# A change to a kernel

A Trainium2 kernel in Tile. Each change is traced through the code before it is run; then its result is given, and at the end why.

## The inputs

From the reference program:

~~~python
D_MODEL = 1024
BATCH = 1
SEQ = 512
DEPTH = 2
CONV_CH = 512
N_HEADS = 8
HEAD_DIM = 64
ATTN_CH = N_HEADS * HEAD_DIM
D_MIX = CONV_CH + ATTN_CH
D_IN = 2 * CONV_CH + 3 * ATTN_CH
CONV_K = 31
GRID_W = 64
WIN_R = 8
WIN_C = 16
Q_CB = 16
N_CB = GRID_W // Q_CB
BAND_C = Q_CB + WIN_C
D_FF = 2816
N_EXPERTS = 8
TOP_K = 2
D_FF_EXPERT = 3584
MOE_BLK = 128
N_DENSE = (DEPTH + 1) // 2
N_MOE = DEPTH // 2
D_PLE = 256
LN_EPS = 1e-5
DEEPNORM_ALPHA = (2.0 * DEPTH) ** 0.25
DEEPNORM_BETA = (8.0 * DEPTH) ** -0.25
kernel_name = "hybrid_conformer_natten_moe_deepnorm_encoder"
_drawn_inputs = setup_inputs
def setup_inputs(seed: int = 0) -> dict:
    key = jax.random.key(seed)
    ks = jax.random.split(key, 32)
    f32 = jnp.float32
    nrm = lambda k, shape, s: jax.random.normal(k, shape, f32) * s
    gain = lambda k, shape: 1.0 + 0.02 * jax.random.normal(k, shape, f32)
    return {
        "x": jax.random.normal(ks[0], (BATCH, SEQ, D_MODEL), f32),
        "p": jax.random.normal(ks[1], (DEPTH, BATCH, SEQ, D_PLE), f32),
        "ln_in_g": gain(ks[2], (D_MODEL,)),
        "ln_in_b": nrm(ks[3], (D_MODEL,), 0.02),
        "w_in": nrm(ks[4], (DEPTH, D_MODEL, D_IN), D_MODEL ** -0.5),
        "b_in": nrm(ks[5], (DEPTH, D_IN), 0.02),
        "conv_w": nrm(ks[6], (DEPTH, CONV_K, CONV_CH), CONV_K ** -0.5),
        "conv_b": nrm(ks[7], (DEPTH, CONV_CH), 0.02),
        "conv_ln_g": gain(ks[8], (DEPTH, CONV_CH)),
        "conv_ln_b": nrm(ks[9], (DEPTH, CONV_CH), 0.02),
        "rpb": nrm(ks[10], (DEPTH, N_HEADS, 2 * WIN_R - 1, 2 * WIN_C - 1), 0.02),
        "w_out": nrm(ks[11], (DEPTH, D_MIX, D_MODEL), D_MIX ** -0.5 * DEEPNORM_BETA),
        "b_out": nrm(ks[12], (DEPTH, D_MODEL), 0.02),
        "ln1_g": gain(ks[13], (DEPTH, D_MODEL)),
        "ln1_b": nrm(ks[14], (DEPTH, D_MODEL), 0.02),
        "ffn_w1": nrm(ks[15], (N_DENSE, D_MODEL, D_FF), D_MODEL ** -0.5),
        "ffn_w3": nrm(ks[16], (N_DENSE, D_MODEL, D_FF), D_MODEL ** -0.5),
        "ffn_w2": nrm(ks[17], (N_DENSE, D_FF, D_MODEL), D_FF ** -0.5 * DEEPNORM_BETA),
        "w_router": nrm(ks[18], (N_MOE, D_MODEL, N_EXPERTS), D_MODEL ** -0.5),
        "moe_w1": nrm(ks[19], (N_MOE, N_EXPERTS, D_MODEL, D_FF_EXPERT), D_MODEL ** -0.5),
        "moe_w3": nrm(ks[20], (N_MOE, N_EXPERTS, D_MODEL, D_FF_EXPERT), D_MODEL ** -0.5),
        "moe_w2": nrm(ks[21], (N_MOE, N_EXPERTS, D_FF_EXPERT, D_MODEL), D_FF_EXPERT ** -0.5 * DEEPNORM_BETA),
        "ple_w": nrm(ks[22], (DEPTH, D_PLE, D_MODEL), D_PLE ** -0.5 * DEEPNORM_BETA),
        "ple_gate_w": nrm(ks[23], (DEPTH, D_MODEL, D_MODEL), D_MODEL ** -0.5),
        "ple_gate_b": nrm(ks[24], (DEPTH, D_MODEL), 0.02),
        "ln2_g": gain(ks[25], (DEPTH, D_MODEL)),
        "ln2_b": nrm(ks[26], (DEPTH, D_MODEL), 0.02),
    }
def setup_inputs(seed=0):
    import zlib
    import numpy as np
    out = dict(_drawn_inputs(seed))
    spreads = {}
    factors = {'b_in': 6.306,
     'conv_b': 4.451,
     'conv_ln_g': 4.884,
     'conv_ln_b': 6.48,
     'rpb': 52.245,
     'ple_gate_b': 24.908,
     'b_out': 3.021}
    for name, (base, spread) in spreads.items():
        noise = np.random.default_rng([zlib.crc32(name.encode()), seed]).standard_normal(out[name].shape)
        drawn = base * np.exp(spread * noise) if base else spread * noise
        out[name] = __import__('jax').numpy.asarray(drawn.astype(out[name].dtype))
    for name, factor in factors.items():
        out[name] = (out[name] * factor).astype(out[name].dtype)
    return out
~~~

## The kernel

This version passes the check below. Parts that the changes do not touch are left out, as marked.

~~~python
from contextlib import ExitStack
import numpy as np
import concourse.bass as bass
import concourse.tile as tile
from concourse import mybir
from concourse._compat import with_exitstack
from concourse.masks import make_identity
F32 = mybir.dt.float32
F32R = mybir.dt.float32r
F16 = mybir.dt.float16
I32 = mybir.dt.int32
U32 = mybir.dt.uint32
AF = mybir.ActivationFunctionType
OP = mybir.AluOpType
# ... lines 15 to 17 left out
P = 128
T = 512
TB = T // P
D = 1024
KD = D // P
DEPTH = 2
CH = 512
CB = CH // P
NH = 8
KW = 31
# ... lines 28 to 31 left out
NCB = GW // QC
# ... lines 33 to 36 left out
NE = 8
FE = 3584
EPS = 1e-5
ALPHA = (2.0 * DEPTH) ** 0.25
NEG = -1.0e30
C_BIN, C_CW, C_CB, C_CG, C_CLB, C_L1G, C_L1B, C_L2G, C_L2B, C_N = 0, 20, 144, 148, 152, 156, 164, 172, 180, 188
# ... lines 43 to 45 left out
def encoder_kernel(ctx: ExitStack, tc: tile.TileContext, A: dict, out: bass.AP, dbg=None):
# ... lines 47 to 49 left out
    const = ctx.enter_context(tc.tile_pool(name="const", bufs=1))
    small = ctx.enter_context(tc.tile_pool(name="small", bufs=4))
    res = ctx.enter_context(tc.tile_pool(name="res", bufs=1))
# ... lines 53 to 55 left out
    def mm_tile(shape=None):
        return psum.tile(shape or [P, 512], F32, tag="mm", name="mm", bufs=6)
    def tp_tile(shape=None):
        return psum.tile(shape or [P, 4, P], F32, tag="tp", name="tp", bufs=2)
    R = [res.tile([P, D], F32, name=f"R{t}") for t in range(TB)]
    for tb in range(TB):
        nc.sync.dma_start(R[tb], A["x"][0, tb * P:(tb + 1) * P, :])
    cols = const.tile([P, DEPTH * C_N + 16], F32, name="cols")
# ... lines 64 to 70 left out
    def col(i, base, k=0):
        c = i * C_N + base + k
        return cols[:, c:c + 1]
    def bcast_row(dst, row):
        n = row.shape[-1]
        nc.sync.dma_start(dst, bass.AP(tensor=row.tensor, offset=row.offset, ap=[[0, P], [1, n]]))
    def split(hi, lo, src, eng=None):
        nc.scalar.activation(hi, src, AF.Copy)
        (eng or nc.vector).tensor_tensor(lo, src, hi.bitcast(F32), op=OP.subtract)
    def mm3(o, lh, ll, rh, rl, start, stop):
        nc.tensor.matmul(o, lhsT=lh, rhs=rh, start=start, stop=False)
        nc.tensor.matmul(o, lhsT=lh, rhs=rl, start=False, stop=False)
        nc.tensor.matmul(o, lhsT=ll, rhs=rh, start=False, stop=stop)
    dense = ExitStack()
    whl = dense.enter_context(tc.tile_pool(name="whl", bufs=3))
    tpool = dense.enter_context(tc.tile_pool(name="tpool", bufs=4))
    def unit():
        return tpool.tile([P, 2, 4, T], F32R, tag="T", name="T")
    def kslice(w, r0, nk, c0, n):
        return w[r0:r0 + nk * P, c0:c0 + n].rearrange("(k p) c -> p k c", p=P)
    class Stream:
        def __init__(self):
            self.specs, self.ready = [], []
        def add(self, a, b, *pieces):
            self.specs.append((a, b, pieces))
        def issue(self, eng=None):
            if not self.specs:
                return
            a, b, pieces = self.specs.pop(0)
            raw = wraw.tile([P, 2048], F32, tag="raw", name="raw")[:, :a * b].rearrange("p (a b) -> p a b", b=b)
            n = b // len(pieces)
            for q, src in enumerate(pieces):
                nc.sync.dma_start(raw[:, :, q * n:(q + 1) * n], src)
            hi = whl.tile([P, 2048], F32R, tag="hi", name="hi")[:, :a * b].rearrange("p (a b) -> p a b", b=b)
            lo = whl.tile([P, 2048], F32R, tag="lo", name="lo")[:, :a * b].rearrange("p (a b) -> p a b", b=b)
            split(hi, lo, raw, eng)
            self.ready.append((hi, lo))
        def next(self):
            return self.ready.pop(0)
    st = Stream()
    FG = ((0, 8), (8, 8), (16, 6))
    for i in range(DEPTH):
        w = A["w_in"][i]
        for h in range(2):
            st.add(4, 512, kslice(w, h * 512, 4, 2048, 512))
        for c in range(4):
            st.add(KD, 256, kslice(w, 0, KD, c * P, P), kslice(w, 0, KD, CH + c * P, P))
            st.add(KD, 256, kslice(w, 0, KD, 1024 + c * P, P), kslice(w, 0, KD, 1536 + c * P, P))
        for ch in range(2):
            for r0 in (512, 0):
                st.add(4, 512, kslice(A["w_out"][i], r0, 4, ch * 512, 512))
        for ch in range(2):
            for h in range(2):
                st.add(4, 512, kslice(A["ple_gate_w"][i], h * 512, 4, ch * 512, 512))
        if i % 2 == 0:
            for f0, nf in FG:
                for f in range(f0, f0 + nf):
                    st.add(KD, 256, kslice(A["ffn_w1"][0], 0, KD, f * P, P), kslice(A["ffn_w3"][0], 0, KD, f * P, P))
                for ch in range(2):
# ... lines 130 to 140 stand in the diff
                nc.vector.bn_stats(s6[:, h], x[:, h * 512:(h + 1) * 512])
            mv = small.tile([P, 2], F32, name="mv")
            nc.vector.bn_aggr(mv, s6)
            ve = small.tile([P, 1], F32, name="ve")
            nc.vector.tensor_scalar(ve, mv[:, 1:2], EPS, None, op0=OP.add)
            rs = small.tile([P, 1], F32, name="rs")
# ... lines 147 to 190 stand in the diff
        for k in range(nk):
            mm3(ps, uh[:, k0 + k, ts], ul[:, k0 + k, ts], w[0][:, k], w[1][:, k], start and k == 0, stop and k == nk - 1)
# ... lines 193 to 199 stand in the diff
            for tb in range(TB):
                if h == 0 and tb == TB - 1 and middle is not None:
                    middle()
                tok_block(pss[tb], tb, hT[h], 0, 4, w, h == 0, h == 1)
# ... lines 204 to 210 stand in the diff
            ap = es.enter_context(tc.tile_pool(name=f"attn{i}", bufs=1))
            vd = dram.tile([T, CH], F32, name=f"vd{i}")
            vb = ap.tile([P, CH], F32, name="vb", tag="u", bufs=3)
            bcast_row(vb, A["b_in"][i, 2048:2560])
            for tb in range(TB):
                vt = ap.tile([P, CH], F32, name="vt", tag="w2k", bufs=4)
                nc.vector.tensor_tensor(vt, vps[tb], vb, op=OP.add)
                nc.sync.dma_start(vd[tb * P:(tb + 1) * P, :], vt)
# ... lines 219 to 224 stand in the diff
            ma_h, ma_l = mixa[:, 0], mixa[:, 1]
            def load_v(hp):
                v = ap.tile([P, NCB, 2, P], F32, name="v", bufs=2)
                for j in range(NCB):
                    for ih in range(2):
                        src = vd[:, :].rearrange("(r c) n -> r c n", c=GW)[ih * 4:ih * 4 + 4, BAND0[j]:BAND0[j] + BAND, hp * P:(hp + 1) * P]
                        nc.sync.dma_start(v[:, j, ih], src)
                vb_hp[hp] = v
            class Tile:
                pass
            def load_bias(t):
                t.E = ap.tile([P, 2, 256], F32, name="E", bufs=2)
                nc.sync.dma_start(t.E, A["bias"][i, t.hp, t.j])
            def stage_a(t):
                q, k = qk[t.hp]
                kv = k.rearrange("p (r c) -> p r c", c=GW)
                ss = mm_tile([P, 2, 256])
                t.S = ap.tile([P, 2, 256], F32, name="S", bufs=3)
                mx = small.tile([P, 2], F32, name="mx")
                sm = small.tile([P, 2], F32, name="sm")
                for s in range(2):
                    hs = slice(s * 64, (s + 1) * 64)
                    nc.tensor.matmul(ss[:, s], lhsT=q[hs, t.j * P:(t.j + 1) * P],
                                     rhs=kv[hs, :, BAND0[t.j]:BAND0[t.j] + BAND], start=True, stop=True)
                    nc.vector.tensor_tensor_reduce(out=t.S[:, s], in0=ss[:, s], in1=t.E[:, s], scale=1.0, scalar=-3.0e38,
                                                   op0=OP.add, op1=OP.max, accum_out=mx[:, s:s + 1])
                nm = small.tile([P, 2], F32, name="nm")
                nc.vector.tensor_scalar(nm, mx, -1.0, None, op0=OP.mult)
                for s in range(2):
                    nc.scalar.activation(t.S[:, s], t.S[:, s], AF.Exp, bias=nm[:, s:s + 1], accum_out=sm[:, s:s + 1])
                t.sm = sm
            def stage_b(t):
                pt = tp_tile()
                for s in range(2):
                    for ih in range(2):
                        nc.tensor.transpose(pt[:, 2 * s + ih], t.S[:, s, ih * P:(ih + 1) * P], ident)
                t.pT = ap.tile([P, 4, P], F32, name="pT", bufs=2)
                nc.scalar.activation(t.pT, pt, AF.Copy)
                t.rc = small.tile([P, 2], F32, name="rc")
                nc.vector.reciprocal(t.rc, t.sm)
            def stage_c(t):
                po = mm_tile([P, 2, 64])
                for s in range(2):
                    for ih in range(2):
                        nc.tensor.matmul(po[:, s], lhsT=t.pT[:, 2 * s + ih], rhs=vb_hp[t.hp][:, t.j, ih, s * 64:(s + 1) * 64],
                                         start=ih == 0, stop=ih == 1)
                t.o = ap.tile([P, 2, 64], F32, name="o", bufs=2)
                nc.vector.tensor_tensor(t.o, po, t.rc[:, :, None].to_broadcast([P, 2, 64]), op=OP.mult)
            def stage_d(t):
                pt = tp_tile([P, P])
                nc.tensor.transpose(pt, t.o.rearrange("p a b -> p (a b)"), ident)
                pv = pt.rearrange("p (r c) -> p r c", c=QC)
                mh = ma_h[:, t.hp].rearrange("p (r c) -> p r c", c=GW)[:, :, t.j * QC:(t.j + 1) * QC]
                ml = ma_l[:, t.hp].rearrange("p (r c) -> p r c", c=GW)[:, :, t.j * QC:(t.j + 1) * QC]
                nc.scalar.activation(mh, pv, AF.Copy)
                nc.vector.tensor_tensor(ml, pv, mh.bitcast(F32), op=OP.subtract)
            def slot(main=None, light=False):
                for t in list(pipe):
                    t.age += 1
                    if t.age == 2:
                        stage_b(t)
                    elif t.age == 3:
                        stage_c(t)
# ... lines 288 to 294 stand in the diff
                    if taps_p:
                        taps_p.pop(0)()
                if main is not None:
                    main()
                if ready:
                    t = ready.pop(0)
                    stage_a(t)
                    pipe.append(t)
                    t.age = 0
                    if ready:
                        load_bias(ready[0])
            def hblock(w, c0, evac):
                o = mm_tile()
                def half(h):
                    def f():
                        th, tl = hT[h][:, 0], hT[h][:, 1]
                        for q in range(4):
                            k = 4 * h + q
                            mm3(o, w[0][:, k, c0:c0 + P], w[1][:, k, c0:c0 + P], th[:, q], tl[:, q], k == 0, k == KD - 1)
# ... lines 314 to 316 left out
                for h in range(2):
                    slot(half(h), light=c0 == 0)
            def glu(cb):
                w = st.next()
                st.issue(nc.gpsimd)
                at = ap.tile([P, T], F32, name="at", tag="w2k", bufs=4)
                tg = ap.tile([P, T], F32, name="tg", tag="w2k", bufs=4)
                u = ap.tile([P, T + 30], F32, name="u", tag="u", bufs=3)
                nc.gpsimd.memset(u[:, :15], 0.0)
                nc.gpsimd.memset(u[:, T + 15:], 0.0)
                hblock(w, 0, lambda o: nc.scalar.activation(at, o, AF.Identity, scale=0.5, bias=hbias[:, cb:cb + 1]))
                hblock(w, P, lambda o: nc.scalar.activation(tg, o, AF.Tanh, scale=0.5, bias=hbias[:, 4 + cb:5 + cb]))
                nc.vector.scalar_tensor_tensor(out=u[:, 15:T + 15], in0=tg, scalar=1.0, in1=at, op0=OP.add, op1=OP.mult)
                y = acc[cb]
                cw = lambda t: col(i, C_CW, cb * KW + t)
# ... lines 332 to 344 stand in the diff
                w = st.next()
                st.issue(nc.gpsimd if hp < 3 else None)
                load_v(hp)
                q = ap.tile([P, T], F32, name="q", bufs=1)
                k = ap.tile([P, T], F32, name="k", bufs=1)
                hblock(w, 0, lambda o: nc.vector.tensor_scalar(
                    q.rearrange("p (j r c) -> p r j c", r=ROWS, c=QC), o.rearrange("p (r j c) -> p r j c", r=ROWS, c=QC),
                    col(i, C_BIN, 8 + hp), 0.125, op0=OP.add, op1=OP.mult))
                hblock(w, P, lambda o: nc.scalar.activation(k, o, AF.Identity, bias=col(i, C_BIN, 12 + hp)))
                qk[hp] = (q, k)
                for j in range(NCB):
# ... lines 356 to 359 left out
                    ready.append(t)
# ... lines 361 to 363 left out
            wo = [st.next()]
            pso = [[None] * TB, [None] * TB]
            def part(ch, tbs, hps):
                def f():
                    for tb in tbs:
                        if pso[ch][tb] is None:
                            pso[ch][tb] = mm_tile()
                        ts = slice(tb * P, (tb + 1) * P)
                        for hp in hps:
                            mm3(pso[ch][tb], ma_h[:, hp, ts], ma_l[:, hp, ts], wo[ch][0][:, hp], wo[ch][1][:, hp], hp == 0, False)
                return f
            for hp in range(3):
                slot(part(0, (0, 1), (hp,)))
            while ready or pipe:
# ... lines 378 to 383 stand in the diff
            for cb in range(CB):
                nc.tensor.matmul(pm, lhsT=onesm, rhs=acc[cb], start=cb == 0, stop=cb == CB - 1)
            pvr = tp_tile([P, 4])
            sqs = []
            for cb in range(CB):
                nc.vector.tensor_tensor(acc[cb], acc[cb], pm, op=OP.subtract)
                sq = ap.tile([P, T], F32, name="sq", tag="w2k", bufs=4)
                nc.scalar.activation(sq, acc[cb], AF.Square)
                sqs.append(sq)
            part(0, (0, 1), (3,))()
            part(0, (2, 3), (0,))()
            for tb in range(TB):
                for cb in range(CB):
                    nc.tensor.matmul(pvr[:, tb:tb + 1], lhsT=sqs[cb][:, tb * P:(tb + 1) * P], rhs=onesm[:, :1],
                                     start=cb == 0, stop=cb == CB - 1)
            ve = small.tile([P, 4], F32, name="ve4")
            nc.vector.tensor_scalar(ve, pvr, EPS, None, op0=OP.add)
            rs = small.tile([P, 4], F32, name="rs4")
            nc.gpsimd.tensor_tensor(rs, ve, neghalf, op=OP.pow)
            part(0, (2,), (1, 2, 3))()
            pr = tp_tile([P, T])
            for tb in range(TB):
                nc.tensor.matmul(pr[:, tb * P:(tb + 1) * P], lhsT=rs[:, tb:tb + 1].to_broadcast([P, P]), rhs=ident,
                                 start=True, stop=True)
            st.issue()
            wc = st.next()
            part(0, (3,), (1, 2, 3))()
            for cb in range(CB):
                nc.vector.tensor_tensor(acc[cb], acc[cb], pr, op=OP.mult)
                nc.scalar.activation(acc[cb], acc[cb], AF.Silu, scale=col(i, C_CG, cb), bias=col(i, C_CLB, cb))
# ... lines 414 to 418 left out
            for tb in range(TB):
                tok_block(pso[0][tb], tb, mixc, 0, 4, wc, False, True)
                add_res(0, tb, pso[0][tb])
            wc = st.next()
# ... lines 423 to 428 left out
    def add_res(ch, tb, ps):
        x = R[tb][:, ch * 512:(ch + 1) * 512]
        nc.vector.tensor_tensor(x, x, ps, op=OP.add)
    class Ple:
        def __init__(self, work, i, hT):
            self.work, self.i, self.hT = work, i, hT
            pr = work.tile([P, TB, DPLE], F32, name="pr", tag="w4k", bufs=2)
            nc.sync.dma_start(pr, A["p"][i, 0].rearrange("(t p) c -> p t c", p=P))
            self.u = work.tile([P, 2, 4, T], F32R, name="U", tag="U", bufs=1)
            self.pT, self.wp = self.u[:, :, 0:2], self.u[:, :, 2:4]
            for k in range(2):
                pt = tp_tile()
                for tb in range(TB):
                    nc.tensor.transpose(pt[:, tb], pr[:, tb, k * P:(k + 1) * P], ident)
                v = pt.rearrange("p a b -> p (a b)")
                nc.scalar.activation(self.pT[:, 0, k], v, AF.Copy)
                nc.vector.tensor_tensor(self.pT[:, 1, k], v, self.pT[:, 0, k].bitcast(F32), op=OP.subtract)
            self.gb = work.tile([P, D], F32, name="gb", tag="bo", bufs=1)
            bcast_row(self.gb, A["ple_gate_b"][i])
        def half(self, ch):
# ... lines 449 to 467 stand in the diff
            gs = [unit() for _ in range((nf + 3) // 4)]
            for f in range(f0, f0 + nf):
                w = st.next()
                ps = []
                for s in range(2):
                    o = mm_tile()
                    for k in range(KD):
                        th, tl = hT[k // 4][:, 0], hT[k // 4][:, 1]
                        mm3(o, w[0][:, k, s * P:(s + 1) * P], w[1][:, k, s * P:(s + 1) * P], th[:, k % 4], tl[:, k % 4], k == 0, k == KD - 1)
                    ps.append(o)
                    if s == 0:
                        st.issue()
                gu = gs[(f - f0) // 4]
                gh, gl = gu[:, 0, (f - f0) % 4], gu[:, 1, (f - f0) % 4]
                s1 = work.tile([P, T], F32, name="s1", tag="w2k", bufs=3)
                nc.scalar.activation(s1, ps[0], AF.Silu)
                nc.vector.tensor_tensor(s1, s1, ps[1], op=OP.mult)
                nc.scalar.activation(gh, s1, AF.Copy)
                nc.vector.tensor_tensor(gl, s1, gh.bitcast(F32), op=OP.subtract)
            for ch in range(2):
                if f0 == 16 and ch == 1:
                    break
                pss = [mm_tile() for _ in range(TB)]
                nchunk = (nf + 3) // 4
                for c in range(nchunk):
                    w = st.next()
                    for tb in range(TB):
                        tok_block(pss[tb], tb, gs[c], 0, min(4, nf - 4 * c), w, c == 0, c == nchunk - 1)
                        if tb == 0:
                            st.issue()
                for tb in range(TB):
                    add_res(ch, tb, pss[tb])
        w = pair_chunks()
        def block(tb):
            ps = mm_tile()
# ... lines 503 to 509 stand in the diff
            nc.sync.dma_start(out[tb * P:(tb + 1) * P, :], R[tb])
    NV = dbg.get("NV", (0, 128, 192, 256, 384, 512))
    iota8 = const.tile([P, NE], F32, name="iota8")
    nc.gpsimd.iota(iota8, pattern=[[1, NE]], base=0, channel_multiplier=0, allow_small_or_imprecise_dtypes=True)
    before = const.tile([P, P], F32, name="before")
    nc.gpsimd.memset(before, 1.0)
    nc.gpsimd.affine_select(out=before, in_=before, pattern=[[1, P]], compare_op=OP.is_gt, fill=0.0, base=0, channel_multiplier=-1)
    ones = const.tile([P, P], F32, name="ones")
    nc.vector.memset(ones, 1.0)
    slot = const.tile([P, TB, NE], F32, name="slot")
    gate = const.tile([P, TB, 2], F32, name="gate")
    dest = const.tile([P, TB, 2], I32, name="dest")
    arm = const.tile([P, NE], I32, name="arm")
    first = const.tile([P, NE], I32, name="first")
    hdram = dram.tile([T, D], F32, name="hdram")
    ydram = dram.tile([3 * T, D], F32, name="ydram")
    def route(rt, hT):
        wr = const.tile([P, KD, NE], F32, name="wr")
        nc.scalar.dma_start(wr.rearrange("p k e -> p (k e)"), A["router"])
        sels, ohs, poss = [], [], []
        for tb in range(TB):
            lg = mm_tile([P, NE])
            ts = slice(tb * P, (tb + 1) * P)
            for k in range(KD):
                for s in range(2):
                    nc.tensor.matmul(lg, lhsT=hT[k // 4][:, s, k % 4, ts].bitcast(F32), rhs=wr[:, k], start=k == 0 and s == 0,
                                     stop=k == KD - 1 and s == 1)
            ls = rt.tile([P, NE], F32, name="ls", bufs=2)
            nc.vector.tensor_copy(ls, lg)
            v8 = rt.tile([P, 8], F32, name="v8", bufs=2)
            nc.vector.max(v8, ls)
            i8 = rt.tile([P, 8], U32, name="i8", bufs=2)
            nc.vector.max_index(i8, v8, ls)
            f8 = rt.tile([P, 8], F32, name="f8", bufs=2)
            nc.vector.tensor_copy(f8, i8)
            oh = const.tile([P, 2, NE], F32, name=f"oh{tb}")
            for s in range(2):
                nc.vector.tensor_scalar(oh[:, s], iota8, f8[:, s:s + 1], None, op0=OP.is_equal)
            sel = const.tile([P, NE], F32, name=f"sel{tb}")
            nc.vector.tensor_tensor(sel, oh[:, 0], oh[:, 1], op=OP.add)
            ed = rt.tile([P, 2], F32, name="ed", bufs=2)
            nc.vector.tensor_scalar(ed, v8[:, 0:2], v8[:, 0:1], None, op0=OP.subtract)
            es = rt.tile([P, 1], F32, name="es", bufs=2)
            nc.scalar.activation(ed, ed, AF.Exp, accum_out=es)
            er = rt.tile([P, 1], F32, name="er", bufs=2)
            nc.vector.reciprocal(er, es)
            nc.vector.tensor_scalar(gate[:, tb], ed, er, None, op0=OP.mult)
            sels.append(sel)
            ohs.append(oh)
        for tb in range(TB):
            pp = mm_tile([P, NE])
            for b in range(tb + 1):
                nc.tensor.matmul(pp, lhsT=before if b == tb else ones, rhs=sels[b], start=b == 0, stop=b == tb)
            pos = rt.tile([P, NE], F32, name="pos", bufs=4)
            nc.vector.tensor_scalar(pos, pp, 1.0, None, op0=OP.add)
            nc.vector.tensor_tensor(slot[:, tb], pos, sels[tb], op=OP.mult)
            nc.vector.tensor_scalar(slot[:, tb], slot[:, tb], -1.0, None, op0=OP.add)
            poss.append(pos)
        pc = mm_tile([P, NE])
        for b in range(TB):
            nc.tensor.matmul(pc, lhsT=ones, rhs=sels[b], start=b == 0, stop=b == TB - 1)
        cnt = rt.tile([P, NE], F32, name="cnt")
        nc.vector.tensor_copy(cnt, pc)
        af = rt.tile([P, NE], F32, name="af")
        nc.vector.tensor_scalar(af, cnt, float(NV[0]), None, op0=OP.is_gt)
        for n in NV[1:-1]:
            nc.vector.scalar_tensor_tensor(out=af, in0=cnt, scalar=float(n), in1=af, op0=OP.is_gt, op1=OP.add)
        nc.vector.tensor_copy(arm, af)
        start = rt.tile([P, NE], F32, name="start")
        nc.vector.memset(start[:, 0:1], 0.0)
        for e in range(1, NE):
            nc.vector.tensor_tensor(start[:, e:e + 1], start[:, e - 1:e], cnt[:, e - 1:e], op=OP.add)
        nc.vector.tensor_copy(first, start)
        for tb in range(TB):
# ... lines 584 to 591 left out
    def moe(mo):
        WS, XS = 1024.0, 16.0
        h16 = mo.tile([P, 2, TB, D], F16, name="h16")
        for q in range(2):
            raw = wraw.tile([P, 2048], F32, tag="raw", name="raw").rearrange("p (a b) -> p a b", b=D)
            nc.sync.dma_start(raw, hdram[q * 256:(q + 1) * 256, :].rearrange("(a p) d -> p a d", p=P))
            hi, lo = h16[:, 0, 2 * q:2 * q + 2], h16[:, 1, 2 * q:2 * q + 2]
# ... lines 599 to 601 left out
        nc.gpsimd.iota(iota, pattern=[[1, T]], base=0, channel_multiplier=0, allow_small_or_imprecise_dtypes=True)
        def mload(a, src):
            raw = wraw.tile([P, 2048], F32, tag="raw", name="raw")[:, :a * 256].rearrange("p (a b) -> p a b", b=256)
            nc.sync.dma_start(raw, src)
            hi = mo.tile([P, 2048], F16, tag="whi", name="whi", bufs=4)[:, :a * 256].rearrange("p (a b) -> p a b", b=256)
            lo = mo.tile([P, 2048], F16, tag="wlo", name="wlo", bufs=4)[:, :a * 256].rearrange("p (a b) -> p a b", b=256)
# ... lines 608 to 610 left out
        def expert(e, n, row):
            w1, w3, w2 = A["moe_w1"][0, e], A["moe_w3"][0, e], A["moe_w2"][0, e]
            nf = FE // P
            S = mo.tile([P, TB, T], F16, name="S", tag="S")
# ... lines 615 to 631 left out
            def mmf(o, hi, lo, x, k, c, start, stop):
                cs = slice(c * P, (c + 1) * P)
# ... lines 634 to 636 left out
            for c in range(nf // 2):
                wa = mload(KD, kslice(w1, 0, KD, c * 256, 256))
                wb = mload(KD, kslice(w3, 0, KD, c * 256, 256))
                for f in range(2):
                    ps = []
# ... lines 642 to 653 left out
            for d in range(4):
                ps = [mm_tile([P, n]) for _ in range(2)]
                for q in range(4):
                    hi, lo = mload(7, kslice(w2, q * 7 * P, 7, d * 256, 256))
                    for c in range(2):
                        for k in range(7):
                            f = 7 * q + k
                            mmf(ps[c], hi, lo, (G[:, 0, f], G[:, 1, f]), k, c, f == 0, f == nf - 1)
                yT = []
                for c in range(2):
                    y = mo.tile([P, T], F32, name="yT", tag="yT", bufs=4)[:, :n]
                    nc.scalar.activation(y, ps[c], AF.Copy, scale=1.0 / (WS * XS))
                    yT.append(y)
                for b in range(0, n, P):
                    m = min(P, n - b)
                    pt = tp_tile([P, 256])
                    for c in range(2):
                        nc.tensor.transpose(pt[:m, c * P:(c + 1) * P], yT[c][:, b:b + m], ident)
                    Y = mo.tile([P, 256], F32, name="Y", tag="Y", bufs=4)
                    nc.vector.tensor_copy(Y[:m], pt[:m])
                    nc.gpsimd.dma_start(ydram[bass.ds(row + b, m), d * 256:(d + 1) * 256], Y[:m])
        for e in range(NE):
            v = nc.values_load(arm[0:1, e:e + 1], min_val=0, max_val=len(NV) - 1)
            row = nc.values_load(first[0:1, e:e + 1], engines=[mybir.EngineType.Pool], min_val=0, max_val=2 * T)
            for a, _ in enumerate(tc.Switch(v, len(NV))):
                if NV[a]:
                    expert(e, NV[a], row)
    def finish(work):
        gr = work.tile([P, D], F32, name="gr")
        br = work.tile([P, D], F32, name="br")
        bcast_row(gr, A["ln2_g"][1])
        bcast_row(br, A["ln2_b"][1])
        for tb in range(TB):
            x = R[tb]
            for s in range(2):
                y = work.tile([P, D], F32, name="y", bufs=4)
                nc.gpsimd.indirect_dma_start(out=y, out_offset=None, in_=ydram[0:2 * T, :],
                                             in_offset=bass.IndirectOffsetOnAxis(ap=dest[:, tb, s:s + 1], axis=0))
                nc.vector.scalar_tensor_tensor(out=x, in0=y, scalar=gate[:, tb, s:s + 1], in1=x, op0=OP.mult, op1=OP.add)
            st = small.tile([P, 2, 6], F32, name="st")
            for h in range(2):
                nc.vector.bn_stats(st[:, h], x[:, h * 512:(h + 1) * 512])
            mv = small.tile([P, 2], F32, name="mv")
            nc.vector.bn_aggr(mv, st)
            ve = small.tile([P, 1], F32, name="ve")
            nc.vector.tensor_scalar(ve, mv[:, 1:2], EPS, None, op0=OP.add)
            rs = small.tile([P, 1], F32, name="rs")
            nc.gpsimd.tensor_tensor(rs, ve, neghalf[:, :1], op=OP.pow)
            xn = work.tile([P, D], F32, name="xn", bufs=2)
            nc.vector.tensor_scalar(xn, x, mv[:, 0:1], rs, op0=OP.subtract, op1=OP.mult)
            nc.vector.tensor_tensor(xn, xn, gr, op=OP.mult)
            nc.vector.tensor_tensor(xn, xn, br, op=OP.add)
            nc.sync.dma_start(out[tb * P:(tb + 1) * P, :], xn)
# ... lines 707 to 762 stand in the diff
    dense.close()
    if stop:
        if stop == "e_1":
            dump()
        return
    with tc.tile_pool(name="moe", bufs=1) as mo:
        moe(mo)
    with tc.tile_pool(name="fin", bufs=1) as work:
        finish(work)
def _cols(x, n):
    return np.ascontiguousarray(x.reshape(n, P).T)
def _host(inputs):
    f = {k: np.asarray(v) for k, v in inputs.items()}
    parts = []
    for i in range(DEPTH):
        parts += [_cols(f["b_in"][i], 20),
                  f["conv_w"][i].reshape(KW, CB, P).transpose(2, 1, 0).reshape(P, CB * KW),
                  _cols(f["conv_b"][i], 4), _cols(f["conv_ln_g"][i], 4), _cols(f["conv_ln_b"][i], 4),
                  _cols(f["ln1_g"][i], 8), _cols(f["ln1_b"][i], 8), _cols(f["ln2_g"][i], 8), _cols(f["ln2_b"][i], 8)]
    parts += [_cols(f["ln_in_g"], 8), _cols(f["ln_in_b"], 8)]
    a = {"cols": np.ascontiguousarray(np.concatenate(parts, axis=1))}
    rpb = f["rpb"]
    pad = np.full((DEPTH, NH, 15, 1), NEG, rpb.dtype)
# ... lines 786 to 790 left out
    bias = np.empty((DEPTH, NH // 2, NCB, P, 2, 256), rpb.dtype)
# ... lines 792 to 822 left out
~~~

## The check

Each version is built for the chip and then run in the instruction-level simulator with its race detector on. The run must end, and the outputs must be finite and agree with the reference within bounds. A version can fail by a data race, a semaphore race, a deadlock, NaN or inf, wrong values, a read of memory that it has not written, or a refusal by the build. The simulator fills memory that was never written with NaN and refuses most reads of bytes that still belong to an earlier tile. Tile gives a tile its slot at its first write; tiles of one tag take their slots in the order in which the code first writes them, while other ready work may be reordered; a deadlock over slots is found when the kernel is built. The race detector takes semaphore waits and drains, with what follows from them, as order. Queue order serves between TensorE's matmuls and transposes, except in the row-tile case below; on another engine it does not order a compute instruction's write after an earlier compute instruction's read, whatever the distance. It also counts as data races, when nothing orders them, two engines on one PSUM bank and 32-partition quadrant, reads included; two matmuls from different row tiles of one tiling mode into one bank and quadrant; and two Pool instructions in which different Q7 cores both read or both write the same 16 partitions, the cores being counted from each operand's start partition. A wait on an engine's compute instruction covers its earlier compute instructions. Most reads of SBUF or PSUM bytes last written under another tensor's name are refused, padding included.

## Change 1, to the kernel above

~~~diff
--- before.py
+++ after.py
@@ -130,11 +130,9 @@
                     for c in range(0, nf, 4):
                         st.add(min(4, nf - c), 512, kslice(A["ffn_w2"][0], (f0 + c) * P, min(4, nf - c), ch * 512, 512))
     class LayerNorm:
-        def __init__(self, work, gcol, bcol, hT, rowg, rowb, after=None):
-            self.a = (work, gcol, bcol, hT, rowg, rowb, after)
-            self.xn = {}
-        def stats(self, tb):
-            work, rowg, rowb, after = self.a[0], self.a[4], self.a[5], self.a[6]
+        def __init__(self, work, gcol, bcol, hT):
+            self.work, self.gcol, self.bcol, self.hT, self.xn = work, gcol, bcol, hT, {}
+        def norm(self, tb):
             x = R[tb]
             s6 = small.tile([P, 2, 6], F32, name="s6")
             for h in range(2):
@@ -147,44 +145,38 @@
             nc.gpsimd.tensor_tensor(rs, ve, neghalf[:, :1], op=OP.pow)
             nm = small.tile([P, 1], F32, name="nmr")
             nc.vector.scalar_tensor_tensor(out=nm, in0=mv[:, 0:1], scalar=-1.0, in1=rs, op0=OP.mult, op1=OP.mult)
-            xn = work.tile([P, D], F32, name="xn", tag="w4k", bufs=2)
+            xn = self.work.tile([P, D], F32, name="xn", tag="w4k", bufs=2)
             nc.scalar.activation(xn, x, AF.Identity, scale=rs, bias=nm)
-            nc.gpsimd.tensor_tensor(x, xn, rowg, op=OP.mult)
-            nc.gpsimd.tensor_tensor(x, x, rowb, op=OP.add)
-            if after is not None:
-                after(tb)
             self.xn[tb] = xn
+        def rows(self, g, b, extra=None):
+            self.rg = self.work.tile([P, D], F32, name="rg", tag="rg", bufs=1)
+            self.rb = self.work.tile([P, D], F32, name="rb", tag="rb", bufs=1)
+            bcast_row(self.rg, g)
+            bcast_row(self.rb, b)
+            if extra is not None:
+                bo = self.work.tile([P, D], F32, name="bo", tag="bo", bufs=1)
+                bcast_row(bo, extra)
+                nc.gpsimd.tensor_scalar(self.rg, self.rg, ALPHA, 0.0, op0=OP.mult, op1=OP.add)
+                nc.gpsimd.tensor_scalar(self.rb, self.rb, ALPHA, 0.0, op0=OP.mult, op1=OP.add)
+                nc.gpsimd.tensor_tensor(self.rb, self.rb, bo, op=OP.add)
+        def update(self, tb):
+            nc.gpsimd.tensor_tensor(R[tb], self.xn[tb], self.rg, op=OP.mult)
+            nc.gpsimd.tensor_tensor(R[tb], R[tb], self.rb, op=OP.add)
         def turn(self, tb):
-            work, gcol, bcol, hT = self.a[:4]
-            xn = self.xn.pop(tb)
+            xn = self.xn[tb]
             for h in range(2):
                 pt = tp_tile()
                 for q in range(4):
                     k = 4 * h + q
                     nc.tensor.transpose(pt[:, q], xn[:, k * P:(k + 1) * P], ident)
-                full = work.tile([P, 4, P], F32, name="full", tag="w2k", bufs=3)
+                full = self.work.tile([P, 4, P], F32, name="full", tag="w2k", bufs=3)
                 for q in range(4):
                     k = 4 * h + q
-                    nc.scalar.activation(full[:, q], pt[:, q], AF.Identity, scale=gcol(k), bias=bcol(k))
-                hi = hT[h][:, 0, :, tb * P:(tb + 1) * P]
-                lo = hT[h][:, 1, :, tb * P:(tb + 1) * P]
+                    nc.scalar.activation(full[:, q], pt[:, q], AF.Identity, scale=self.gcol(k), bias=self.bcol(k))
+                hi = self.hT[h][:, 0, :, tb * P:(tb + 1) * P]
+                lo = self.hT[h][:, 1, :, tb * P:(tb + 1) * P]
                 nc.vector.tensor_copy(hi, full)
                 nc.vector.tensor_tensor(lo, full, hi.bitcast(F32), op=OP.subtract)
-    def residual_rows(work, g, b, extra, alpha=ALPHA):
-        gA = work.tile([P, D], F32, name="gA", tag="gA", bufs=1)
-        bA = work.tile([P, D], F32, name="bA", tag="bA", bufs=1)
-        bcast_row(gA, g)
-        bcast_row(bA, b)
-        if alpha == 1.0:
-            return gA, bA
-        nc.scalar.activation(gA, gA, AF.Copy, scale=ALPHA)
-        if extra is not None:
-            bo = work.tile([P, D], F32, name="bo", tag="bo", bufs=1)
-            bcast_row(bo, extra)
-            nc.vector.scalar_tensor_tensor(out=bA, in0=bA, scalar=ALPHA, in1=bo, op0=OP.mult, op1=OP.add)
-        else:
-            nc.scalar.activation(bA, bA, AF.Copy, scale=ALPHA)
-        return gA, bA
     def tok_block(ps, tb, un, k0, nk, w, start, stop):
         uh, ul = un[:, 0], un[:, 1]
         ts = slice(tb * P, (tb + 1) * P)
@@ -193,7 +185,7 @@
     def pair_chunks():
         a, b = st.next(), st.next()
         return a, b
-    def half_blocks(hT, done, middle=None):
+    def half_blocks(hT, done, middle=None, eng=None):
         pss = [mm_tile() for _ in range(TB)]
         for h in range(2):
             w = st.next()
@@ -204,7 +196,7 @@
                 if h:
                     done(tb, pss[tb])
                 if tb == 0:
-                    st.issue()
+                    st.issue(eng if h == 0 else None)
         return pss
     def proj_phase(i, hT, vps):
         with ExitStack() as es:
@@ -219,6 +211,7 @@
             hbias = ap.tile([P, 8], F32, name="hbias")
             nc.vector.tensor_scalar(hbias, cols[:, i * C_N:i * C_N + 8], 0.5, None, op0=OP.mult)
             acc = [ap.tile([P, T], F32, name=f"acc{c}") for c in range(CB)]
+            acc2 = ap.tile([P, T], F32, name="acc2")
             taps_v, taps_p = [], []
             qk, vb_hp, ready, pipe = {}, {}, [], []
             mixa = unit()
@@ -288,7 +281,7 @@
                     elif t.age == 4:
                         stage_d(t)
                         pipe.remove(t)
-                for _ in range((2 if light else 3) + (2 if pipe else 0)):
+                for _ in range(4 if pipe else 1 if light else 3):
                     if taps_v:
                         taps_v.pop(0)()
                 for _ in range(2):
@@ -332,13 +325,18 @@
                 nc.vector.tensor_scalar(y, u[:, :T], cw(0), col(i, C_CB, cb), op0=OP.mult, op1=OP.add)
                 def tap_v(t):
                     nc.vector.scalar_tensor_tensor(out=y, in0=u[:, t:t + T], scalar=cw(t), in1=y, op0=OP.mult, op1=OP.add)
-                def tap_p(t):
+                def tap_p(t, y):
                     tm = ap.tile([P, T], F32, name="tm", tag="w2k", bufs=4)
                     nc.scalar.activation(tm, u[:, t:t + T], AF.Copy, scale=cw(t))
                     nc.gpsimd.tensor_tensor(y, y, tm, op=OP.add)
                 for t in range(1, KW):
                     if cb == 1:
-                        taps_p.append(lambda t=t: tap_p(t))
+                        taps_p.append(lambda t=t: tap_p(t, y))
+                    elif cb == 3 and t > 17:
+                        if t == 18:
+                            taps_p.append(lambda t=t: nc.scalar.activation(acc2, u[:, t:t + T], AF.Copy, scale=cw(t)))
+                        else:
+                            taps_p.append(lambda t=t: tap_p(t, acc2))
                     else:
                         taps_v.append(lambda t=t: tap_v(t))
             def qkproj(hp):
@@ -378,6 +376,7 @@
                 slot()
             while taps_v or taps_p:
                 slot()
+            nc.vector.tensor_tensor(acc[3], acc[3], acc2, op=OP.add)
             mixc = unit()
             mh, ml = mixc[:, 0], mixc[:, 1]
             pm = mm_tile()
@@ -449,19 +448,23 @@
             raw = wraw.tile([P, 2048], F32, tag="raw", name="raw")[:, :1024].rearrange("p (a b) -> p a b", b=512)
             nc.sync.dma_start(raw, kslice(A["ple_w"][self.i], 0, 2, ch * 512, 512))
             split(self.wp[:, 0], self.wp[:, 1], raw)
+        def emb(self, tb):
+            ts = slice(tb * P, (tb + 1) * P)
+            pp = mm_tile()
+            for k in range(2):
+                mm3(pp, self.pT[:, 0, k, ts], self.pT[:, 1, k, ts], self.wp[:, 0, k], self.wp[:, 1, k], k == 0, k == 1)
+            self.pp[tb] = pp
         def done(self, ch):
             cs = slice(ch * 512, (ch + 1) * 512)
-            pT, wp = self.pT, self.wp
+            self.pp = {}
             def f(tb, ps):
-                ts = slice(tb * P, (tb + 1) * P)
-                pp = mm_tile()
-                for k in range(2):
-                    mm3(pp, pT[:, 0, k, ts], pT[:, 1, k, ts], wp[:, 0, k], wp[:, 1, k], k == 0, k == 1)
+                if tb not in self.pp:
+                    self.emb(tb)
                 z = self.work.tile([P, 512], F32, name="z", tag="w2k", bufs=3)
                 nc.vector.tensor_tensor(z, ps, self.gb[:, cs], op=OP.add)
-                nc.scalar.activation(z, z, AF.Tanh, scale=0.5)
-                nc.vector.scalar_tensor_tensor(out=z, in0=z, scalar=1.0, in1=pp, op0=OP.add, op1=OP.mult)
-                nc.vector.scalar_tensor_tensor(out=R[tb][:, cs], in0=z, scalar=0.5, in1=R[tb][:, cs], op0=OP.mult, op1=OP.add)
+                nc.scalar.activation(z, z, AF.Sigmoid)
+                nc.vector.tensor_tensor(z, z, self.pp[tb], op=OP.mult)
+                nc.vector.scalar_tensor_tensor(out=R[tb][:, cs], in0=R[tb][:, cs], scalar=ALPHA, in1=z, op0=OP.mult, op1=OP.add)
             return f
     def ffn(work, hT, ln, vnext):
         for g, (f0, nf) in enumerate(FG):
@@ -503,7 +506,6 @@
             tok_block(ps, tb, gs[0], 0, 4, w[0], True, False)
             tok_block(ps, tb, gs[1], 0, 2, w[1], False, True)
             add_res(1, tb, ps)
-            ln.stats(tb)
         return block
     def dump():
         for tb in range(TB):
@@ -707,56 +709,73 @@
     dense.enter_context(tc.manual_schedule())
     hT = [unit(), unit()]
     with tc.tile_pool(name="ln0", bufs=1) as work:
-        gA, bA = residual_rows(work, A["ln_in_g"], A["ln_in_b"], A["b_out"][0])
         base = DEPTH * C_N
-        ln = LayerNorm(work, lambda k: cols[:, base + k:base + k + 1], lambda k: cols[:, base + 8 + k:base + 9 + k], hT, gA, bA)
+        ln = LayerNorm(work, lambda k: cols[:, base + k:base + k + 1], lambda k: cols[:, base + 8 + k:base + 9 + k], hT)
         for tb in range(TB):
-            ln.stats(tb)
-            if tb:
+            ln.norm(tb)
+            if tb == 0:
+                ln.rows(A["ln_in_g"], A["ln_in_b"], A["b_out"][0])
+            else:
                 ln.turn(tb - 1)
-            if 0 < tb < 3:
-                st.issue()
-        vps = half_blocks(hT, lambda tb, ps: None, lambda: ln.turn(TB - 1))
+                ln.update(tb - 1)
+            if tb == 1 or tb == 3:
+                st.issue(nc.gpsimd)
+        def middle():
+            ln.turn(TB - 1)
+            ln.update(TB - 1)
+        vps = half_blocks(hT, lambda tb, ps: None, middle)
     for i in range(DEPTH):
         moe_layer = i % 2 == 1
         last_block = proj_phase(i, hT, vps)
         with tc.tile_pool(name=f"mid{i}", bufs=1) as work:
-            gA, bA = residual_rows(work, A["ln1_g"][i], A["ln1_b"][i], None, 1.0 if moe_layer else ALPHA)
             hT = [unit(), unit()]
-            def spill(tb):
-                nc.sync.dma_start(hdram[tb * P:(tb + 1) * P, :], R[tb])
-                nc.scalar.activation(R[tb], R[tb], AF.Copy, scale=ALPHA)
-            ln = LayerNorm(work, lambda k: col(i, C_L1G, k), lambda k: col(i, C_L1B, k), hT, gA, bA, spill if moe_layer else None)
+            ln = LayerNorm(work, lambda k: col(i, C_L1G, k), lambda k: col(i, C_L1B, k), hT)
             ple = Ple(work, i, hT)
+            def after(tb):
+                ln.update(tb)
+                if moe_layer:
+                    nc.sync.dma_start(hdram[tb * P:(tb + 1) * P, :], R[tb])
             for tb in range(TB):
                 last_block(tb)
-                ln.stats(tb)
-                if tb:
+                ln.norm(tb)
+                if tb == 0:
+                    ln.rows(A["ln1_g"][i], A["ln1_b"][i])
+                else:
                     ln.turn(tb - 1)
+                    after(tb - 1)
                 if tb == 1:
                     st.issue()
             ple.half(0)
+            done = ple.done(0)
             def middle():
+                ple.emb(0)
+                ple.emb(1)
                 ln.turn(TB - 1)
+                after(TB - 1)
                 if moe_layer:
                     route(work, hT)
-            half_blocks(hT, ple.done(0), middle)
+            half_blocks(hT, done, middle)
             ple.half(1)
             half_blocks(hT, ple.done(1))
             st.issue()
             if i == 0:
-                gA, bA = residual_rows(work, A["ln2_g"][i], A["ln2_b"][i], A["b_out"][i + 1])
-                ln = LayerNorm(work, lambda k: col(0, C_L2G, k), lambda k: col(0, C_L2B, k), None, gA, bA)
                 block = ffn(work, hT, ln, None)
                 hT = [unit(), unit()]
-                ln.a = ln.a[:3] + (hT,) + ln.a[4:]
+                ln = LayerNorm(work, lambda k: col(0, C_L2G, k), lambda k: col(0, C_L2B, k), hT)
                 for tb in range(TB):
                     block(tb)
-                    if tb:
+                    ln.norm(tb)
+                    if tb == 0:
+                        ln.rows(A["ln2_g"][i], A["ln2_b"][i], A["b_out"][i + 1])
+                        st.issue()
+                    else:
                         ln.turn(tb - 1)
-                    if tb == 0 or tb == TB - 1:
-                        st.issue()
-                vps = half_blocks(hT, lambda tb, ps: None, lambda: ln.turn(TB - 1))
+                        ln.update(tb - 1)
+                st.issue(nc.gpsimd)
+                def middle():
+                    ln.turn(TB - 1)
+                    ln.update(TB - 1)
+                vps = half_blocks(hT, lambda tb, ps: None, middle)
                 if stop == "ln2_0":
                     dump()
                     break
~~~

### Trace

1. The diff, in its order.
 - `LayerNorm`: `stats` becomes `norm`, `rows` and `update`. Tags `rg`, `rb`, `bo` (bufs=1) replace `gA`, `bA`, `bo`. `turn` no longer pops `self.xn`.
 - `residual_rows` is removed.
 - `half_blocks` gains `eng`, used in one `st.issue`.
 - `proj_phase`: new tile `acc2`, new tap rate, taps 18 to 30 of `cb == 3` go to `acc2`, and a final add into `acc[3]`.
 - `Ple`: `emb` is split out, the gate uses Sigmoid, ALPHA is applied in `done`.
 - `ffn`: `ln.stats(tb)` leaves `block`.
 - Main body: new order of norm, rows, turn, update and issue; `spill` becomes `after`; `emb(0)`, `emb(1)` move into `middle`.

2. Does a w4k slot close on itself? In `mid`, `pr` takes one of two slots, and xn0 the other. xn1 takes the slot of `pr`, whose transposes stand in `Ple.__init__`. At tb=1 the order is norm(1), turn(0), update(0). At tb=2 `norm(2)` writes xn2, and every reader of xn0 precedes it. At tb=3, xn3 follows turn(1) and update(1). xn3 is read in `middle`, inside the pool. In ln0 and ln2 the same sequence runs without `pr`. Keeping the Python entry in `self.xn` adds no access. No cycle.

3. Is R right at each reader? `norm(tb)` reads R[tb] and `update(tb)` overwrites it later with xn*rg+rb. Between them nothing touches R[tb]: `block(tb+1)` or `last_block(tb+1)`, where they come, touch R[tb+1]. For tb=3 the update is in `middle`, at h=0, while `done` reads R at h=1. `proj_phase` starts after `half_blocks` returns. With `extra`, rg = ALPHA*g and rb = ALPHA*b + b_out, the old values.

4. Is ALPHA applied exactly once after ln1? `rows(A["ln1_g"][i], A["ln1_b"][i])` leaves R unscaled. `done` computes `R*ALPHA + z` over `cs`, once for ch=0 and once for ch=1, and these cover 1024 columns. The FFN's `add_res` comes later. In the MoE layer the DMA to `hdram` follows `update` and takes unscaled R, as the old spill did before its scaling. For tb=3 it stands in `middle`, ahead of the first `done`. The old gate 0.5*(tanh(z/2)+1)*pp equals sigmoid(z)*pp. Values agree.

5. Gate operands: `tensor_tensor(z, ps, gb)` has one PSUM input and `tensor_tensor(z, z, self.pp[tb])` has one. Both write SBUF. Sigmoid is a ScalarE function in the Trainium skill's page "ScalarE: Activation LUTs", with a budget of 40 ULP. Legal and accurate enough.

6. Do `emb(0)` and `emb(1)` overrun six mm slots? `middle` runs at h=0, tb=3, before the first write of pss[3]. Held: pss[0..2] and pp0, pp1, five slots. In layer 1 `route` then writes lg0 into the sixth; `tensor_copy(ls, lg)` frees it for lg1, and so on through four lg, four pp and one pc, each read before the next is first written. Could slots go strictly in rotation, so that lg1 waits on pss[0]? The passing code puts nine route tiles beside three held pss, which a strict rotation would already have locked; slots come from a free pool. pss[3] then takes the sixth. At h=1, `done(0)` reads pss[0] and pp0 and frees both, likewise tb=1, and `emb(2)` finds four free. With ch=1 nothing is emitted early, so four pss plus one pp fit.

7. Are the inputs of the early `emb` written, and is `self.pp` there? `ple.half(0)` writes `wp` before `done = ple.done(0)`, which sets `self.pp = {}` before `middle`. `pT` is written in the constructor. `ple.half(1)` overwrites `wp` after all four ch=0 emb calls. `ple.done(1)` resets the dictionary. Closed.

8. Weight stream, three hi/lo slots. ln0 issues at tb=1 and tb=3, two in all as before, ahead of `half_blocks`. `mid` keeps its issue at tb=1. For ln2, `pair_chunks` holds two; the issue at tb=0 takes the third slot. The next one stands after the loop, where `block(3)` has already read the pair. The two following next() calls find two entries. The Pool form of `split` subtracts SBUF tiles only.

9. Row tiles. Layer 0's `gb` holds tag `bo` until `done(1)`; the ln2 `bo` is first written by `bcast_row(bo, extra)` after that. ln1's rg and rb are last read in `after(3)`, before ln2's rows. In ln0 the three are fresh. All are written by DMA before Pool reads them. The Pool operations are full 128-partition SBUF operands starting at 0, so cores do not cross.

10. Taps at a lower rate: can u3's first memset meet three held `u` slots? Tag `u` has bufs=3: vb, u0, u1; u2 takes vb's slot. u3 needs u0 fully tapped in code order. The call order (lines 361 to 363) is left out, but the stream's specs alternate glu c and qk c, and each routine takes `st.next()`. Each routine runs four slots. After glu(0), u0 has 30 vector taps queued. qkproj(0), pipe empty: 1+1+3+3 = 8. glu(1): the first slot pops 1, then stage_a fills pipe, and 4+4+4 follow, total 21. qkproj(1): three slots at 4 give 33, past 30. glu(3) comes eight slots after qkproj(1). u0 is free in time, so no cycle appears.

11. Tap coverage for cb=3: t=0 in the `tensor_scalar` on y, t=1..17 in `taps_v` (17), t=18 writes `acc2` first, t=19..30 add to it (12). Total 30 plus the first. `taps_p` is popped from the front, so cb=1's 30 come first and t=18 precedes 19. The lambdas bind `t=t`; y and u belong to that glu call. `while taps_v or taps_p` empties both lists before `acc[3] += acc2`, which precedes the `pm` matmuls. The tiles `tm` (w2k, bufs=4) live only from ACT to Pool, beside at most `at` and `tg`, and end before the four `sq`.

12. Cross-engine order on acc2: ACT writes, Pool adds, then DVE reads. All are accesses to one Tile tile, so the RAW, WAR and WAW edges become waits; the same holds for R between Pool, DMA and DVE.

13. Space: `acc2` adds 2048 bytes per partition to the attention pool. The other replacements are one for one. The bufs of `wraw` are in lines left out, so the total cannot be formed; what is printed does not exceed the usable size by itself. This is the remaining uncertainty.

14. Names: `ffn(work, hT, ln, None)` now receives the ln1 object and `block` no longer uses it. The new ln is built on the new hT before `turn`. New hT units are first written in turn(0), after `ffn` has finished with the old pair, so four tpool slots suffice. The closures `after` and `middle` run before `ln` is rebound.

15. Weighing: no fault was found. The riskiest new access is the early `emb` pair beside `route` on the mm tag. It is closed by `nc.vector.tensor_copy(ls, lg)` freeing the sixth slot each trip and by pss[3] being unwritten then. Second is u3's slot, closed by the count 33 against 30. Unseen space is the only open item. The forecast is a pass.

Verdict before the run: it passes the check (chance of passing: 86 in 100).

### Result

The version deadlocked.

~~~text
DeadlockException: Deadlock detected!
Tile E_1629 (needed by I-1630, InstDMACopy from kernel.py::230) is waiting for a slot of tag 'E' (without tag= or offset=, a tile's tag is its name) of pool 'attn0' (bufs=2); all of that tag's slots are held by E_1571, E_1602.
Tile acc2_434 (needed by I-1452, InstActivation from kernel.py::337) is waiting for a slot of tag 'acc2' (without tag= or offset=, a tile's tag is its name) of pool 'attn0' (bufs=1); all of that tag's slots are held by acc2_432.
If the tiles on a line above must be live at the same time, raise bufs= for their tag or give some of them another tag.
  line 838, in kernel: with tile.TileContext(nc) as tc:
~~~

## Trying a fix

The second line names two tiles of tag `acc2` in `attn0`. `acc2_434`, wanted at line 337 by the `activation` of tap 18, is the new tile. `acc2_432` is `acc[2]`: `name=f"acc{c}"` gives it the name "acc2" at c=2, and without `tag=` the name is the tag. The change's `name="acc2"` thus joins a one-slot tag. `acc[2]` is written in `glu(2)` and read until its last Silu, while tap 18 and the add into `acc[3]` come before those reads. The slot cannot be freed first. The line on `E_1629` likely follows: I-1630 is later, behind the blocked work. Both accumulators are live, so the repair must supply separate slots. A distinct name does so; `bufs=2` would work by enlarging an accidental tag. No other printed new name collides.

~~~diff
--- before.py
+++ after.py
@@ -212,5 +212,5 @@
             nc.vector.tensor_scalar(hbias, cols[:, i * C_N:i * C_N + 8], 0.5, None, op0=OP.mult)
             acc = [ap.tile([P, T], F32, name=f"acc{c}") for c in range(CB)]
-            acc2 = ap.tile([P, T], F32, name="acc2")
+            acc2 = ap.tile([P, T], F32, name="accp")
             taps_v, taps_p = [], []
             qk, vb_hp, ready, pipe = {}, {}, [], []
~~~

With tag `accp` the new tile has its own slot, `acc[2]` keeps tag `acc2`, and tap 18 waits on neither. The values stay those of the change. The slot adds a real 2048 bytes per partition, which the shared tag had hidden; printed attention tiles take about 50 KiB, but left-out buffers prevent a full total. A later deadlock on `mm` or `u` could also have been hidden, though their counts close. A pass is likely. Chance of passing: 88 in 100.

The patched version was refused by the build.

~~~text
ValueError: Not enough space for pool "attn0" with 51.40625 kb per partition, max_allocated=0 in MemoryType.SB. There was 49.625 kb per partition left
  Pool allocated at kernel.py:203
  line 839, in kernel: encoder_kernel(tc, aps, o[0])
~~~

### A second try, on top of the first

The first fault is gone: the tile no longer has tag `acc2`. The new fault is the space cost it hid. While `acc2` shared the slot of `acc[2]` it took no bytes; as `accp` it adds T*4 = 2048 bytes, 2 kb. `attn0` now asks for 51.40625 kb of 49.625 kb left; without it the figure is 49.40625 kb. The repair can give the accumulator a slot already paid for. Tag `w2k` has four slots of that size. The accumulator lives from tap 18 to the add into `acc[3]`. By its first write `glu(3)` has read its `at` and `tg` for `u`, and every `vt` was stored earlier. Only `tm` tiles, each ending at its Pool add, stand beside it. The four `sq` come after that add.

~~~diff
--- before.py
+++ after.py
@@ -212,5 +212,5 @@
             nc.vector.tensor_scalar(hbias, cols[:, i * C_N:i * C_N + 8], 0.5, None, op0=OP.mult)
             acc = [ap.tile([P, T], F32, name=f"acc{c}") for c in range(CB)]
-            acc2 = ap.tile([P, T], F32, name="accp")
+            acc2 = ap.tile([P, T], F32, name="accp", tag="w2k", bufs=4)
             taps_v, taps_p = [], []
             qk, vb_hp, ready, pipe = {}, {}, [], []
~~~

The pool returns to 49.40625 kb, under 49.625 kb. The slot is assigned at tap 18, not at the early `tile()` call, so `at` and `tg` are not crowded; three slots remain for `tm`, and the final add frees the fourth before the `sq` tiles need all four. Tile orders the reuse, and the first write fills all 512 columns. The remaining risk is a later slot cycle that neither message could show. It weighs little. Chance of passing: 88 in 100.

The patched version passed the check.

The run confirms that `accp` in a `w2k` slot fits the space and leaves no slot cycle; the patched version was not run on a chip. The patch cures the fault and keeps the change, but gives up one slot of overlap for `tm`. "`bufs=2` would work" is false: a second `acc2` slot needs the same refused 2 kb. "its last Silu": `acc[2]` has one, and left-out lines may read it later. The second try's claim that only `tm` tiles stand beside the accumulator in tag `w2k` rests on the printed lines; the calls of `glu` and `qkproj` are left out.

## Why change 1 failed

The rule is the one that the message states: without `tag=` or `offset=`, a tile's tag is its name. An f-string name counts as the string that it yields. Before the change each of the four names from `name=f"acc{c}"` had one tile in the pool, so `bufs=1` was enough.

The second fault follows another rule: without `offset=`, every tag of a pool takes its own slots, and their sum must fit what is left per partition. Before the change no fifth accumulator had to be paid for.

On a chip. The build stops while the instructions are being ordered, so no program exists and nothing reaches a chip.

The trace in hindsight. The miss begins in step 1, which lists "new tile `acc2`" without its tag, and no later step forms the tag. Step 11 follows the taps and step 12 the engine order on `acc2`, both assuming a slot of its own. Expanding `name=f"acc{c}"` for c = 0 to 3, one line above the new tile, would have shown the match.

Step 11's own remark that the add precedes the `pm` matmuls supplies half of the cycle; the other half is that `acc[2]` is still read by its Silu.

Step 13 is false for this version: under a shared tag `acc2` adds no slot and no bytes. The 2048 bytes came only with a tag of its own, and there the open item of step 13 was real: the build refused the pool. The patched version avoids them by using a `w2k` slot. Step 15's "no fault was found" falls with these. The tap totals (17 + 1 + 12 = 30) and, with the call order that step 10 infers, its 33 against 30 recount correctly.

To carry over. When a change adds a tile, write out its tag, which is its name where it has neither `tag=` nor `offset=`, and compare it with every tag in that pool, expanding f-strings such as `f"acc{c}"` over their range. If one matches, compare `bufs` with the number of tiles live together. Before giving the tile a slot of its own, check that the pool has the space, or look for a tag whose slots are free over its life.
